# A change to a kernel

A Trainium2 kernel in raw Bass. Each change is traced through the code before it is run; then its result is given, and at the end why.

## The inputs

From the reference program:

~~~python
D_MODEL = 1024
BATCH = 1
SEQ = 256
DEPTH = 1
HEAD_DIM = 64
N_HEADS_MOBA = 8
N_HEADS_SB = 8
D_MOBA = N_HEADS_MOBA * HEAD_DIM
D_SB = N_HEADS_SB * HEAD_DIM
D_MIX = D_MOBA + D_SB
MOBA_BLOCK = 256
MOBA_TOPK = 3
MOBA_Q_CHUNK = 128
SB_Q_BLOCK = 128
REL_BUCKETS = 32
REL_MAX_DIST = 128
PEER_HEADS = 8
PEER_N_KEYS = 128
PEER_N_EXPERTS = PEER_N_KEYS * PEER_N_KEYS
PEER_D_KEY = 256
PEER_TOPK = 16
PEER_TOKEN_CHUNK = 128
PLE_DIM = 256
EPS = 1e-6
kernel_name = "hybrid_moba_stickbreak_peer_layer"
_drawn_inputs = setup_inputs
def setup_inputs(seed: int = 0) -> dict:
    key = jax.random.key(seed)
    ks = jax.random.split(key, 20)
    f = jnp.float32
    nrm = lambda k, shape, s: jax.random.normal(k, shape, f) * s
    gain = lambda k, shape: 1.0 + 0.05 * jax.random.normal(k, shape, f)
    return {
        "x": nrm(ks[0], (BATCH, SEQ, D_MODEL), 1.0),
        "p": nrm(ks[1], (DEPTH, BATCH, SEQ, PLE_DIM), 1.0),
        "rel_bias": nrm(ks[2], (REL_BUCKETS, N_HEADS_MOBA), 0.5),
        "attn_norm": gain(ks[3], (DEPTH, D_MODEL)),
        "w_in": nrm(ks[4], (DEPTH, D_MODEL, 3 * D_MIX), D_MODEL ** -0.5),
        "q_norm": gain(ks[5], (DEPTH, HEAD_DIM)),
        "k_norm": gain(ks[6], (DEPTH, HEAD_DIM)),
        "out_norm_moba": gain(ks[7], (DEPTH, D_MOBA)),
        "out_norm_sb": gain(ks[8], (DEPTH, D_SB)),
        "w_out": nrm(ks[9], (DEPTH, D_MIX, D_MODEL), D_MIX ** -0.5),
        "ffn_norm": gain(ks[10], (DEPTH, D_MODEL)),
        "peer_query": nrm(ks[11], (DEPTH, D_MODEL, PEER_HEADS, PEER_D_KEY), D_MODEL ** -0.5),
        "peer_sub_keys": nrm(ks[12], (DEPTH, 2, PEER_N_KEYS, PEER_D_KEY // 2), (PEER_D_KEY // 2) ** -0.5),
        "peer_u": nrm(ks[13], (DEPTH, PEER_N_EXPERTS, D_MODEL), D_MODEL ** -0.5),
        "peer_v": nrm(ks[14], (DEPTH, PEER_N_EXPERTS, D_MODEL), PEER_HEADS ** -0.5),
        "ple_norm": gain(ks[15], (DEPTH, D_MODEL)),
        "w_ple_gate": nrm(ks[16], (DEPTH, D_MODEL, D_MODEL), D_MODEL ** -0.5),
        "w_ple": nrm(ks[17], (DEPTH, PLE_DIM, D_MODEL), PLE_DIM ** -0.5),
    }
def setup_inputs(seed=0):
    import zlib
    import numpy as np
    out = dict(_drawn_inputs(seed))
    spreads = {}
    factors = {'ple_norm': 8.0}
    for name, (base, spread) in spreads.items():
        noise = np.random.default_rng([zlib.crc32(name.encode()), seed]).standard_normal(out[name].shape)
        drawn = base * np.exp(spread * noise) if base else spread * noise
        out[name] = __import__('jax').numpy.asarray(drawn.astype(out[name].dtype))
    for name, factor in factors.items():
        out[name] = (out[name] * factor).astype(out[name].dtype)
    return out
~~~

## The kernel

This version passes the check below. Parts that the changes do not touch are left out, as marked.

~~~python
from contextlib import ExitStack
import numpy as np
import concourse.bass as bass
from concourse import mybir
P = 128
SEQ = 256
D = 1024
DC = D // P
TT = SEQ // P
HD = 64
NH = 8
REL = 32
# ... lines 13 to 17 left out
EPS = 1e-6
SCALE = HD ** -0.5
GW = 512
# ... lines 21 to 34 left out
Q_M, K_M, Q_S, K_S, V_M, V_S = range(6)
OUT0, QUERY0, N_GROUPS = 6, 8, 12
def layer_program(nc, x, p_t, rel_bias, bucket_onehot, consts, gains, qk_gain, w_in, w_out, w_query,
# ... lines 38 to 41 left out
    with ctx:
# ... lines 43 to 48 left out
        ZONE = at
        BIG = ZONE + 4 * 13312
# ... lines 51 to 54 left out
        xt_hi = tile("xt_hi", [P, DC, SEQ], where["xt_hi"], f32r)
        xt_lo = tile("xt_lo", [P, DC, SEQ], where["xt_lo"], f32r)
        cst = tile("cst", [P, 5, P], where["cst"])
        gain = tile("gain", [P, 4, DC], where["gains"])
        qkg = tile("qkg", [P, 2], where["qkg"])
        stats = tile("stats", [P, 192], where["stats"])
        ident, neg_tri, neg_ones, iota = cst[:, 0, :], cst[:, 1, :], cst[:, 2, :], cst[:, 3, :]
        flip = cst[:, 4, :]
        w_raw = tile("w_raw", [P, 2, DC, GW], BIG)
        w_hi = tile("w_hi", [P, 2, DC, GW], BIG + 4 * 8192, f32r)
        w_lo = tile("w_lo", [P, 2, DC, GW], BIG + 4 * 16384, f32r)
        UP = BIG + 4 * 24576
        bias = tile("bias", [P, NH, SEQ], UP)
        skew = tile("skew", [P, NH, SEQ], UP + 4 * 6144)
        v_all = tile("v_all", [P, TT, 2 * NH * HD], UP + 4 * 2048)
        qk_nat = tile("qk_nat", [P, TT, 2 * NH, HD], UP + 4 * 4096)
        o_nat = tile("o_nat", [P, TT, D], UP + 4 * 4096)
# ... lines 72 to 96 left out
        xs_end = tile("xs_end", [P, TT, D], BIG + 4 * 21504)
        sig = tile("sig", [P, 4, 512], BIG + 4 * 24576)
# ... lines 99 to 102 left out
        sb_sp = tile("sb_sp", [P, 2, 1536], ZONE + 4 * 5120)
        sb_w = tile("sb_w", [P, 2, 1536], ZONE + 4 * 8192)
        qkt_m = tile("qkt_m", [P, 8, SEQ], ZONE + 4 * 11264)
        xs = tile("xs", [P, TT, D], ZONE + 4 * 5120)
# ... lines 107 to 116 left out
        t_hi = tile("t_hi", [P, RING, D], ZONE + 4 * 7168, f32r)
        o = ZONE + 4 * 11264
        pick_t = tile("pick_t", [P, 3, SEQ], o); o += 4 * 768
        sk = tile("sk", [P, 2, N_KEYS], o); o += 4 * 256
        pick = tile("pick", [P, TT, 2, P], o); o += 4 * 512
        gate = tile("gate", [P, TT, PH, TOPK], o); o += 4 * 256
# ... lines 123 to 138 stand in the diff
        group_out = sem("group_out")
        qk_mean, qk_root, qk_normed = sem("qk_mean"), sem("qk_root"), sem("qk_normed")
        qkt_done, qkt_out = sem("qkt_done"), sem("qkt_out")
        z_done, z_softplus, sp_added, sp_masked = sem("z_done"), sem("z_softplus"), sem("sp_added"), sem("sp_masked")
        z_read, cum_done, w_exp, w_masked = sem("z_read"), sem("cum_done"), sem("w_exp"), sem("w_masked")
        qk_done, qk_biased, s_shifted, s_exp = sem("qk_done"), sem("qk_biased"), sem("s_shifted"), sem("s_exp")
        pt_done, pt_out, pv_done, pv_out = sem("pt_done"), sem("pt_out"), sem("pv_done"), sem("pv_out")
        spv_done, spv_out = sem("spv_done"), sem("spv_out")
        h1_ready, query_ready, sk_loaded = sem("h1_ready"), sem("query_ready"), sem("sk_loaded")
        s_done, s_out = sem("s_done"), sem("s_out")
        t_loaded = [sem(f"t_loaded{q}") for q in range(RING)]
        t_hi_ready, t_lo_ready, t_lo_pool = sem("t_hi_ready"), sem("t_lo_ready"), sem("t_lo_pool")
        halves_done, ones_ready, late_used = sem("halves_done"), sem("ones_ready"), sem("late_used")
        table_row = sem("table_row")
        hid_done, gelu_done = sem("hid_done"), sem("gelu_done")
        hit_ready, hit_used = sem("hit_ready"), sem("hit_used")
        hit_eq = sem("hit_eq")
        gate_shifted, gate_exp, picks_ready = sem("gate_shifted"), sem("gate_exp"), sem("picks_ready")
        pick_t_done, pick_t_out = sem("pick_t_done"), sem("pick_t_out")
        hot_i_diff, hot_i_square = sem("hot_i_diff"), sem("hot_i_square")
        hot_i_ready, hot_j_ready, gates_done, gated = (sem("hot_i_ready"), sem("hot_j_ready"), sem("gates_done"),
                                                       sem("gated"))
        g_hi_ready, g_lo_ready, v_used = sem("g_hi_ready"), sem("g_lo_ready"), sem("v_used")
        wg_loaded, wp_loaded, wg_hi_ready, wg_lo_ready = sem("wg_loaded"), sem("wp_loaded"), sem("wg_hi_ready"), sem("wg_lo_ready")
# ... lines 163 to 196 stand in the diff
            sp.wait_ge(tab_stored, 16)
            sp.dma_start(skew[:, :, :], bass.AP(table, 0, [[1, P], [TAB, NH], [1, SEQ]])).then_inc(bias_loaded, 16)
            for n in range(2, N_GROUPS):
                load_group(n)
                if n == 9:
                    sp.wait_ge(spv_out, 2)
                    sp.wait_ge(pv_out, 2)
                    sp.dma_start(sk[:, :, :], subkeys_t).then_inc(sk_loaded, 16)
                    for q in range(RING):
                        sp.dma_start(t_raw[:, q, :], u_chunks[q]).then_inc(t_loaded[q], 16)
# ... lines 207 to 209 left out
            with sp.Fori(1, N_KEYS // RING) as i:
                for q in range(RING):
                    sp.wait_ge(hid_done, RING * i + q - RING + 1)
# ... lines 213 to 216 left out
            def v_loads(first, last, gate_weights):
                with sp.Fori(first, last) as i:
# ... lines 219 to 222 left out
                    for q in range(RING):
                        sp.wait_ge(v_used, RING * i + q - RING + 1)
                        load_chunk(v_chunks, q, RING * i + q)
            v_loads(1, 12, False)
            sp.wait_ge(g_lo_ready, 32)
            v_loads(12, 20, True)
            v_loads(20, 23, False)
            sp.wait_ge(g_lo_ready, 82)
# ... lines 231 to 240 stand in the diff
            def link(ins):
                steps[0] += 1
# ... lines 243 to 297 stand in the diff
                nc.scalar.activation(qkt_m[:, 2 * b:2 * b + 2, :].rearrange("p a b -> p (a b)"), bank[b][:, :],
                                     ACT.Copy, scale=qkg[:, b // 2:b // 2 + 1]).then_inc(qkt_out, 1)
            split_group(4)
            out_of_psum(K_S)
            split_group(5)
            for e in range(2):
                act.wait_ge(z_done, e + 1)
                for b in range(3):
                    src = bank[3 * e + b][:, :]
# ... lines 307 to 318 stand in the diff
            for e in range(2):
                act.wait_ge(cum_done, e + 1)
                for b in range(3):
                    nc.scalar.activation(sb_w[:, e, 512 * b:512 * (b + 1)], bank[3 * e + b][:, :], ACT.Exp,
                                         scale=SCALE).then_inc(w_exp, 1)
            act.wait_ge(s_shifted, 2)
            nc.scalar.activation(s1[:, :, :], s1[:, :, :], ACT.Exp).then_inc(s_exp, 1)
            for b in range(6):
                act.wait_ge(pt_done, b + 1)
# ... lines 328 to 351 stand in the diff
            split_group(11)
            query_part(2)
            def table_hi(q, count):
                act.wait_ge(t_loaded[q % RING], 16 * count)
                nc.scalar.activation(t_hi[:, q % RING, :], t_raw[:, q % RING, :], ACT.Copy).then_inc(t_hi_ready, 1)
# ... lines 357 to 395 left out
            def gated_hi(k, n):
                src = slots[:, bass.ds(n, 1), :].rearrange("p o t -> p (o t)")
# ... lines 398 to 408 left out
            def gate_weights_hi(c):
                act.wait_ge(wg_loaded, 16 * DC)
                at = bass.ds(c, 1)
                nc.scalar.activation(wg_hi[:, at, :], wg_raw[:, at, :], ACT.Copy).then_inc(wg_hi_ready, 1)
# ... lines 413 to 419 left out
            nc.scalar.activation(wp_hi[:, :, :], wp_raw[:, :, :], ACT.Copy).then_inc(ple_hi, 1)
            nc.scalar.activation(pt_hi[:, :, :], pt_raw[:, :, :], ACT.Copy).then_inc(ple_hi, 1)
            with act.Fori(24, N_KEYS // RING - 1) as i:
                for q in range(RING):
                    v_step(q, i)
                gate_weights_hi(i - 24)
# ... lines 426 to 437 stand in the diff
            def link(ins):
                steps[0] += 1
# ... lines 440 to 476 stand in the diff
            for tt in range(TT):
                link(nc.vector.tensor_tensor(square[:, :, :], qk_nat[:, tt, :, :], qk_nat[:, tt, :, :], ALU.mult))
                link(nc.vector.tensor_reduce(QSS[:, 16 * tt:16 * tt + 16], square[:, :, :], AX.X, ALU.add))
            nc.vector.tensor_scalar(QSS, QSS, 1.0 / HD, EPS, ALU.mult, ALU.add).then_inc(qk_mean, 1)
            dve.wait_ge(qk_root, 1)
            link(nc.vector.reciprocal(QRSTD, QRSTD))
            for tt in range(TT):
                r = QRSTD[:, 16 * tt:16 * tt + 16].unsqueeze(2).to_broadcast([P, 2 * NH, HD])
                nc.vector.tensor_tensor(qk_nat[:, tt, :, :], qk_nat[:, tt, :, :], r, ALU.mult).then_inc(qk_normed, 1)
# ... lines 486 to 495 stand in the diff
                for e in range(2):
                    a, b = first + e, first + e + 2 * n - 1
                    ins = nc.vector.scalar_tensor_tensor(
                        out=dst[:, a:b:2, :], in0=bank[6 + e][:, :].rearrange("p (a b) -> p a b", a=n), scalar=SCALE,
                        in1=bias[:, a:b:2, s_from:SEQ], op0=ALU.mult, op1=ALU.add)
                ins.then_inc(qk_biased, 1)
            def shifted(tt, s, mx):
                dve.wait_ge(qk_biased, [1, 3][tt])
                link(nc.vector.tensor_reduce(mx, s[:, :, :], AX.X, ALU.max))
                n = [P, SEQ][tt]
                nc.vector.tensor_tensor(s[:, :, :], s[:, :, :], mx.unsqueeze(2).to_broadcast([P, NH, n]),
                                        ALU.subtract).then_inc(s_shifted, 1)
            biased(0, s0, 0, 4, P)
            biased(1, s1, 0, 2, 0)
# ... lines 510 to 515 stand in the diff
                link(nc.vector.reciprocal(SUM[:, 8 * tt:8 * tt + 8], SUM[:, 8 * tt:8 * tt + 8]))
            split_group(7)
            for tt in range(TT):
                dve.wait_ge(pv_done, tt + 1)
                r = SUM[:, 8 * tt:8 * tt + 8].unsqueeze(2).to_broadcast([P, NH, HD])
# ... lines 521 to 536 stand in the diff
            def table_lo(q, count):
                dve.wait_ge(t_hi_ready, count)
                nc.vector.tensor_tensor(t_lo[:, q % RING, :], t_raw[:, q % RING, :],
                                        t_hi[:, q % RING, :].bitcast(f32), ALU.subtract).then_inc(t_lo_ready, 1)
            table_lo(0, 1)
            dve.wait_ge(s_out, 8)
            def top16(jobs):
# ... lines 544 to 556 left out
                first = each(lambda src, v, i, rest: nc.vector.max(v[:, 0:8], src))
# ... lines 558 to 560 left out
                last = after(second, lambda src, v, i, rest: nc.vector.max_index(i[:, 8:16], v[:, 8:16], rest))
                dve.wait_ge(dve_step, last[-1])
            def halves(tt, g):
                top16([(scores[:, tt, g + k, :], top_v[:, tt, g + k, :], top_i[:, tt, g + k, :], rest[:, k, 0:P])
                       for k in range(2)])
            def pairs_of(tt):
# ... lines 567 to 569 left out
                for a, n, m in BLOCKS:
                    ins = nc.vector.tensor_tensor(
# ... lines 572 to 650 left out
            def gated_set(b, s):
                dve.wait_ge(gates_done, s + 1)
                dst = slots[:, :, bass.ds(4 * s, 4)]
                nc.vector.tensor_tensor(dst, dst, bank[b][:, :].rearrange("p (t j) -> p j t", t=4),
                                        ALU.mult).then_inc(gated, 1)
            def late_gelu(q, n, count):
                dve.wait_ge(gelu_done, n + 1)
                dve.wait_ge(gated, count)
                dst = slots[:, bass.ds(n, 1), :].rearrange("p o t -> p (o t)")
# ... lines 660 to 683 left out
            def gated_lo(k, n):
                dve.wait_ge(g_hi_ready, n + 1)
                src = slots[:, bass.ds(n, 1), :].rearrange("p o t -> p (o t)")
# ... lines 687 to 694 left out
            def gate_weights_lo(c):
                dve.wait_ge(wg_hi_ready, c + 1)
                at = bass.ds(c, 1)
                nc.vector.tensor_tensor(wg_lo[:, at, :], wg_raw[:, at, :], wg_hi[:, at, :].bitcast(f32),
                                        ALU.subtract).then_inc(wg_lo_ready, 1)
# ... lines 700 to 707 left out
                v_step(q, N_KEYS // RING - 1, skip=(RING, RING + 1))
            gate_weights_lo(DC - 1)
            dve.wait_ge(v_used, N_KEYS)
            for tt in range(TT):
# ... lines 712 to 719 stand in the diff
                nc.vector.tensor_tensor(sig[:, u, :], sig[:, u, :], bank[4 + u][:, :],
                                        ALU.mult).then_inc(sig_used, 1)
                dve.wait_ge(sig_used, u + 1)
                nc.vector.tensor_tensor(h[:, tt, 512 * q:512 * q + 512], h[:, tt, 512 * q:512 * q + 512],
                                        sig[:, u, :], ALU.add).then_inc(y_ready, 1)
        @block.gpsimd
        def _(pool):
# ... lines 727 to 785 left out
            nc.gpsimd.tensor_tensor(wp_lo[:, :, :], wp_raw[:, :, :], wp_hi[:, :, :].bitcast(f32),
                                    ALU.subtract).then_inc(ple_lo, 1)
            nc.gpsimd.tensor_tensor(pt_lo[:, :, :], pt_raw[:, :, :], pt_hi[:, :, :].bitcast(f32),
                                    ALU.subtract).then_inc(ple_lo, 1)
# ... lines 790 to 804 stand in the diff
                    mm(dst, ah, bh, start=(c == 0), stop=False)
# ... lines 806 to 833 stand in the diff
            for b in range(4):
                mm(bank[b][:, :], flip, skew[:, 2 * b:2 * b + 2, :].rearrange("p a b -> p (a b)"), start=True,
                   stop=True).then_inc(flip_done, 1)
            pe.wait_ge(group_out, 2)
            columns_group(Q_S, 4)
# ... lines 839 to 846 left out
            pe.wait_ge(group_out, 4)
            columns_group(K_S, 6)
            pe.wait_ge(qkt_out, 4)
            pe.wait_ge(group_out, 8)
            for e in range(2):
                r = slice(HD * e, HD * (e + 1))
                for i in range(4):
                    mm(bank[3 * e + i // 2][:, 256 * (i % 2):256 * (i % 2) + 256], qkt_s[r, 4 + i, 0:P], qkt_s[r, i, :],
                       start=(i % 2 == 0), stop=True, skip_group_check=True)
                for i in range(4):
# ... lines 857 to 866 stand in the diff
                width = P * (tt + 1)
                for i in range(n):
                    for e in range(2):
                        hh = first + 2 * i + e
                        rows = slice(HD * e, HD * (e + 1))
                        ins = mm(bank[6 + e][:, width * i:width * (i + 1)], qkt_m[rows, hh // 2, P * tt:P * (tt + 1)],
                                 qkt_m[rows, 4 + hh // 2, 0:width], start=True, stop=True)
# ... lines 874 to 899 left out
            pe.wait_ge(pt_out, 2)
            for hh in range(NH):
                ins = mm(bank[6][:, HD * hh:HD * (hh + 1)], probs_t[:, hh // 4, P * (hh % 4):P * (hh % 4 + 1)],
                         v_all[:, 0, HD * hh:HD * (hh + 1)], start=True, stop=True)
            ins.then_inc(pv_done, 1)
            for hh in range(NH):
                if hh % 2 == 0:
                    pe.wait_ge(pt_out, 3 + hh // 2)
                place = (2 + hh // 2) % 4
                for ss in range(2):
                    c = 256 * (hh % 2) + P * ss
# ... lines 911 to 941 stand in the diff
                tt, g0 = u // 4, 4 * (u % 4)
                b = [0, 1, 2, 3, 6, 7, 0, 1][u]
                if u >= 6:
                    pe.wait_ge(s_out, u - 5)
                t = slice(P * tt, P * (tt + 1))
# ... lines 947 to 998 left out
            def expert_sum(q, i, first=False):
# ... lines 1000 to 1004 left out
                for tt in range(TT):
                    t = slice(P * tt, P * (tt + 1))
                    for w in range(2):
                        d = slice(512 * w, 512 * (w + 1))
                        dst = bank[2 * tt + w][:, :]
# ... lines 1010 to 1020 left out
            pe.wait_ge(ple_lo, 2)
            for u in range(4):
                tt, q = u // 2, u % 2
                t, d = slice(P * tt, P * (tt + 1)), slice(512 * q, 512 * (q + 1))
# ... lines 1025 to 1035 stand in the diff
def bucket_table():
    dist = 255 - np.arange(TAB)
    n = np.maximum(dist, 0)
    exact = REL // 2
# ... lines 1040 to 1052 left out
def kernel(**inputs):
# ... lines 1054 to 1056 left out
    w_in = by_group(a["w_in"][0])[[0, 1, 3, 4, 2, 5]]
# ... lines 1058 to 1084 left out
~~~

## The check

Each version is built for the chip and then run in the instruction-level simulator with its race detector on. The run must end, and the outputs must be finite and agree with the reference within bounds. A version can fail by a data race, a semaphore race, a deadlock, NaN or inf, wrong values, a read of memory that it has not written, or a refusal by the build. The simulator fills memory that was never written with NaN and refuses most reads of bytes that still belong to an earlier tile. The race detector takes semaphore waits and drains, with what follows from them, as order. Queue order serves between TensorE's matmuls and transposes, except in the row-tile case below; on another engine it does not order a compute instruction's write after an earlier compute instruction's read, whatever the distance. It also counts as data races, when nothing orders them, two engines on one PSUM bank and 32-partition quadrant, reads included; two matmuls from different row tiles of one tiling mode into one bank and quadrant; and two Pool instructions in which different Q7 cores both read or both write the same 16 partitions, the cores being counted from each operand's start partition. A wait on an engine's compute instruction covers its earlier compute instructions. Most reads of SBUF or PSUM bytes last written under another tensor's name are refused, padding included.

## Change 1, to the kernel above

~~~diff
--- before.py
+++ after.py
@@ -123,16 +123,27 @@
         assert o <= BIG
         bank = [ctx.enter_context(nc.psum_tensor(f"bank{b}", [P, 512], f32)) for b in range(8)]
         table = nc.dram_tensor("bias_table", (NH, TAB), f32, kind="Internal")
+        def xt_half(k, c):
+            return half(c // 2 + (4 if k == 2 else 0), c % 2)
+        def end_t(tt, c):
+            return bank[2 * tt + c // 4][:, P * (c % 4):P * (c % 4 + 1)]
+        def out_bank(g, part, tt):
+            return [6, 4, 0, 2][2 * g + part] + tt
         def half(b, j):
             return bank[b][:, 256 * j:256 * (j + 1)]
         def sem(name):
             return ctx.enter_context(nc.semaphore(name))
-        x_loaded, small_loaded, tab_loaded = sem("x_loaded"), sem("small_loaded"), sem("tab_loaded")
+        small_loaded, tab_loaded = sem("small_loaded"), sem("tab_loaded")
+        x_loaded = [sem(f"x_loaded{tt}") for tt in range(TT)]
         tab_made, tab_copied = sem("tab_made"), sem("tab_copied")
         tab_stored, bias_loaded = sem("tab_stored"), sem("bias_loaded")
         flip_done, bias_ready = sem("flip_done"), sem("bias_ready")
         w_loaded = [sem("w_loaded0"), sem("w_loaded1")]
         w_hi_ready, w_lo_ready, w_used = sem("w_hi_ready"), sem("w_lo_ready"), sem("w_used")
+        w0_loaded = [sem(f"w0_loaded{b}") for b in range(4)]
+        w0_hi_ready, w0_lo_ready = sem("w0_hi_ready"), sem("w0_lo_ready")
+        v_tile_done, v_out = sem("v_tile_done"), sem("v_out")
+        out_done = sem("out_done")
         squares_done, mean_ready, root_ready = sem("squares_done"), sem("mean_ready"), sem("root_ready")
         xs_ready, xt_done, xt_hi_ready, xt_lo_ready = (sem("xs_ready"), sem("xt_done"), sem("xt_hi_ready"),
                                                        sem("xt_lo_ready"))
@@ -163,34 +174,43 @@
         ple_hi, ple_lo, ple_done = sem("ple_hi"), sem("ple_lo"), sem("ple_done")
         h2_ready, gate_done, sig_ready, sig_used, y_ready, stored = (
             sem("h2_ready"), sem("gate_done"), sem("sig_ready"), sem("sig_used"), sem("y_ready"), sem("stored"))
+        end_t_done, end_hi_ready, end_lo_ready, end_rstd_ready = (sem("end_t_done"), sem("end_hi_ready"),
+                                                                  sem("end_lo_ready"), sem("end_rstd_ready"))
         act_step, dve_step, pool_step = sem("act_step"), sem("dve_step"), sem("pool_step")
         block = ctx.enter_context(nc.Block())
         def u_lo(q, i):
             return (t_lo_pool, (RING - 1) * i + q) if q else (t_lo_ready, i + 1)
         v_lo = N_KEYS // RING + 1 - LEAD
+        def used(n):
+            if n < OUT0:
+                return w_used, n + 1
+            return (out_done, 4 * (n - OUT0 + 1)) if n < QUERY0 else (w_used, n + 1 - (QUERY0 - OUT0))
         def w_source(n):
             if n < OUT0:
                 return w_in[n]
             return w_out[n - OUT0] if n < QUERY0 else w_query[n - QUERY0]
-        SS, RSTD = stats[:, 0:4], stats[:, 4:8]
         QSS, QRSTD = stats[:, 8:40], stats[:, 40:72]
         MX0, MX1, SUM = stats[:, 72:80], stats[:, 80:88], stats[:, 88:104]
         GSUM = stats[:, 104:120]
-        MS = stats[:, 120:124]
+        def norm_stats(k):
+            return (stats[:, 120 + 12 * k + 4 * q:124 + 12 * k + 4 * q] for q in range(3))
         @block.sync
         def _(sp):
             for tt in range(TT):
-                sp.dma_start(h[:, tt, :], x[tt * P:(tt + 1) * P, :]).then_inc(x_loaded, 16)
+                sp.dma_start(h[:, tt, :], x[tt * P:(tt + 1) * P, :]).then_inc(x_loaded[tt], 16)
             sp.dma_start(cst[:, :, :], consts).then_inc(small_loaded, 16)
             sp.dma_start(gain[:, :, :], gains).then_inc(small_loaded, 16)
+            for b in range(4):
+                sp.dma_start(w_raw[:, 0, 2 * b:2 * b + 2, :], w_in[0, :, 2 * b:2 * b + 2, :]).then_inc(w0_loaded[b], 16)
             sp.dma_start(qkg[:, :], qk_gain).then_inc(small_loaded, 16)
             sp.dma_start(tab_in[:, 0:TAB], bucket_onehot).then_inc(tab_loaded, 16)
             sp.dma_start(tab_in[0:REL, TAB:TAB + NH], rel_bias).then_inc(tab_loaded, 16)
             def load_group(n):
-                if n >= 2:
-                    sp.wait_ge(w_lo_ready, n - 1)
+                if n == 2:
+                    sp.wait_ge(w0_lo_ready, 4)
+                elif n > 2:
+                    sp.wait_ge(w_lo_ready, n - 2)
                 sp.dma_start(w_raw[:, n % 2, :, :], w_source(n)).then_inc(w_loaded[n % 2], 16)
-            load_group(0)
             load_group(1)
             sp.wait_ge(tab_copied, 1)
             sp.dma_start(table.ap(), tab_out[:, :]).then_inc(tab_stored, 16)
@@ -231,10 +251,12 @@
             sp.dma_start(wp_raw[:, :, :], w_ple).then_inc(wp_loaded, 16)
             sp.dma_start(pt_raw[:, :, :], p_t).then_inc(wp_loaded, 16)
             v_loads(23, N_KEYS // RING, False)
-            for tt in range(TT):
-                sp.wait_ge(y_ready, 2 * (tt + 1))
-                sp.dma_start(out[tt * P:(tt + 1) * P, :], h[:, tt, :]).then_inc(stored, 16)
-            sp.wait_ge(stored, 16 * TT)
+            for u in range(4):
+                tt, q = u // 2, u % 2
+                sp.wait_ge(y_ready, u + 1)
+                sp.dma_start(out[tt * P:(tt + 1) * P, 512 * q:512 * (q + 1)], h[:, tt, 512 * q:512 * (q + 1)]
+                             ).then_inc(stored, 16)
+            sp.wait_ge(stored, 16 * 4)
         @block.scalar
         def _(act):
             steps = [0]
@@ -243,55 +265,57 @@
                 ins.then_inc(act_step, 1)
                 act.wait_ge(act_step, steps[0])
             def split_group(n):
-                act.wait_ge(w_loaded[n % 2], 16 * (n // 2 + 1))
+                act.wait_ge(w_loaded[n % 2], 16 * ((n + 1) // 2))
                 if n >= 2:
-                    act.wait_ge(w_used, n - 1)
+                    act.wait_ge(*used(n - 2))
                 nc.scalar.activation(w_hi[:, n % 2, :, :], w_raw[:, n % 2, :, :], ACT.Copy).then_inc(w_hi_ready, 1)
-            def norm(k, src, halves, xs=xs):
-                n = D // halves
-                for tt in range(TT):
-                    for q in range(halves):
-                        c = tt * halves + q
-                        nc.scalar.activation(xs[:, tt, q * n:(q + 1) * n], src[:, tt, q * n:(q + 1) * n], ACT.Square,
-                                             accum_out=SS[:, c:c + 1]).then_inc(squares_done, 1)
-                act.wait_ge(mean_ready, k + 1)
-                nc.scalar.activation(RSTD[:, 0:TT * halves], MS[:, 0:TT * halves], ACT.Sqrt).then_inc(root_ready, 1)
-            def transposed_hi(k):
-                for b in range(4):
-                    act.wait_ge(xt_done, 4 * k + b + 1)
-                    for c in (2 * b, 2 * b + 1):
-                        ins = nc.scalar.activation(xt_hi[:, c, :], half(b, c % 2), ACT.Copy, scale=gain[:, k, c:c + 1])
-                    ins.then_inc(xt_hi_ready, 1)
+            def squares(k, c, tt, src, dump):
+                ss = list(norm_stats(k))[0]
+                nc.scalar.activation(dump, src, ACT.Square, accum_out=ss[:, c:c + 1]).then_inc(squares_done, 1)
+            def root(k, first, last):
+                _, ms, rstd = norm_stats(k)
+                nc.scalar.activation(rstd[:, first:last], ms[:, first:last], ACT.Sqrt).then_inc(root_ready, 1)
+            def transposed_hi(k, b):
+                act.wait_ge(xt_done, 4 * k + b + 1)
+                for c in (2 * b, 2 * b + 1):
+                    ins = nc.scalar.activation(xt_hi[:, c, :], xt_half(k, c), ACT.Copy, scale=gain[:, k, c:c + 1])
+                ins.then_inc(xt_hi_ready, 1)
             def out_of_psum(n):
-                act.wait_ge(w_used, n + 1)
+                act.wait_ge(*used(n))
                 b = 4 if n in (Q_M, Q_S) else 6
                 for q in range(2):
                     if n in (Q_M, K_M):
                         dst = qk_nat[:, q, NH * n:NH * (n + 1), :].rearrange("p a b -> p (a b)")
-                    elif n in (Q_S, K_S):
+                    else:
                         g = 4 * (n - Q_S) + 2 * q
                         dst = qkt_s[:, g:g + 2, :].rearrange("p a b -> p (a b)")
-                    else:
-                        dst = v_all[:, q, 512 * (n - V_M):512 * (n - V_M + 1)]
                     nc.scalar.copy(dst, bank[b + q][:, :]).then_inc(group_out, 1)
-            act.wait_ge(x_loaded, 16 * TT)
-            norm(0, h, 1)
-            split_group(0)
+            nc.scalar.preload_act_table(ACT.Sqrt)
+            for tt in range(TT):
+                act.wait_ge(x_loaded[tt], 16)
+                squares(0, tt, tt, h[:, tt, :], xs[:, tt, :])
+            for tt in range(TT):
+                act.wait_ge(mean_ready, tt + 1)
+                root(0, tt, tt + 1)
             act.wait_ge(small_loaded, 48)
-            transposed_hi(0)
+            for b in range(4):
+                act.wait_ge(w0_loaded[b], 16)
+                nc.scalar.activation(w_hi[:, 0, 2 * b:2 * b + 2, :], w_raw[:, 0, 2 * b:2 * b + 2, :],
+                                     ACT.Copy).then_inc(w0_hi_ready, 1)
+                transposed_hi(0, b)
+            split_group(1)
             act.wait_ge(tab_made, 1)
             nc.scalar.copy(tab_out[:, :], bank[7][0:NH, 0:TAB]).then_inc(tab_copied, 1)
-            split_group(1)
             out_of_psum(Q_M)
             split_group(2)
+            out_of_psum(K_M)
             for b in range(4):
                 act.wait_ge(flip_done, b + 1)
                 nc.scalar.copy(bias[:, 2 * b:2 * b + 2, :].rearrange("p a b -> p (a b)"), bank[b][:, :]).then_inc(
                     bias_ready, 1)
-            out_of_psum(K_M)
+            split_group(3)
             act.wait_ge(qk_mean, 1)
             nc.scalar.activation(QRSTD, QSS, ACT.Sqrt).then_inc(qk_root, 1)
-            split_group(3)
             out_of_psum(Q_S)
             for b in range(4):
                 act.wait_ge(qkt_done, b + 1)
@@ -307,12 +331,12 @@
                     nc.scalar.activation(sb_w[:, e, 512 * b:512 * (b + 1)], src, ACT.Relu, scale=SCALE)
                     ins = nc.scalar.activation(sb_sp[:, e, 512 * b:512 * (b + 1)], src, ACT.Abs, scale=SCALE)
                 link(ins)
+            nc.scalar.activation(sb_sp[:, 0, :], sb_sp[:, 0, :], ACT.Exp, scale=-1.0)
+            link(nc.scalar.activation(sb_sp[:, 1, :], sb_sp[:, 1, :], ACT.Exp, scale=-1.0))
             for e in range(2):
-                link(nc.scalar.activation(sb_sp[:, e, :], sb_sp[:, e, :], ACT.Exp, scale=-1.0))
                 nc.scalar.activation(sb_sp[:, e, :], sb_sp[:, e, :], ACT.Ln, bias=1.0).then_inc(z_softplus, 1)
-            out_of_psum(V_M)
+            nc.scalar.preload_act_table(ACT.Exp)
             split_group(6)
-            out_of_psum(V_S)
             split_group(7)
             act.wait_ge(s_shifted, 1)
             nc.scalar.activation(s0[:, :, :], s0[:, :, :], ACT.Exp).then_inc(s_exp, 1)
@@ -328,24 +352,35 @@
                 if b >= 4:
                     act.wait_ge(pv_done, 1)
                 nc.scalar.copy(probs_t[:, b % 4, :], bank[b][:, :]).then_inc(pt_out, 1)
+            nc.scalar.preload_act_table(ACT.Sqrt)
+            for tt in range(TT):
+                act.wait_ge(pv_out, tt + 1)
+                squares(1, tt, tt, o_nat[:, tt, 0:512], xs[:, tt, 0:512])
             for tt in range(TT):
                 act.wait_ge(spv_done, tt + 1)
-                nc.scalar.copy(o_nat[:, tt, 512:1024], bank[tt][:, :]).then_inc(spv_out, 1)
+                nc.scalar.copy(o_nat[:, tt, 512:1024], bank[4 + tt][:, :]).then_inc(spv_out, 1)
+            for b in range(4):
+                transposed_hi(1, b)
             act.wait_ge(spv_out, 2)
-            act.wait_ge(pv_out, 2)
-            norm(1, o_nat, 2)
-            transposed_hi(1)
-            act.wait_ge(h1_ready, 4)
-            norm(2, h, 1)
+            for tt in range(TT):
+                squares(1, 2 + tt, tt, o_nat[:, tt, 512:1024], xs[:, tt, 512:1024])
+            act.wait_ge(mean_ready, 3)
+            root(1, 0, 4)
             split_group(8)
-            transposed_hi(2)
+            for tt in range(TT):
+                act.wait_ge(h1_ready, 3 + tt)
+                squares(2, tt, tt, h[:, tt, :], xs[:, tt, :])
+                act.wait_ge(mean_ready, 4 + tt)
+                root(2, tt, tt + 1)
+            for b in range(4):
+                transposed_hi(2, b)
             split_group(9)
             def query_part(n):
-                act.wait_ge(w_used, QUERY0 + n + 1)
+                act.wait_ge(*used(QUERY0 + n))
                 for q in range(2):
                     g = 4 * n + 2 * q
                     nc.scalar.copy(query[:, g:g + 2, :].rearrange("p a b -> p (a b)"),
-                                   bank[4 + 2 * (n % 2) + q][:, :]).then_inc(query_ready, 1)
+                                   bank[2 * (n % 2) + q][:, :]).then_inc(query_ready, 1)
             query_part(0)
             split_group(10)
             query_part(1)
@@ -426,12 +461,23 @@
             for q in range(RING):
                 v_step(q, N_KEYS // RING - 1, skip=(RING, RING + 1))
             gate_weights_hi(DC - 1)
-            act.wait_ge(h2_ready, 4)
-            norm(3, h, 1, xs_end)
-            transposed_hi(3)
+            for tt in range(TT):
+                act.wait_ge(end_t_done, tt + 1)
+                for c in range(DC):
+                    ins = nc.scalar.activation(xt_hi[:, c, P * tt:P * (tt + 1)], end_t(tt, c), ACT.Copy,
+                                               scale=gain[:, 3, c:c + 1])
+                ins.then_inc(end_hi_ready, 1)
+            for tt in range(TT):
+                squares(3, tt, tt, h[:, tt, :], xs_end[:, tt, :])
+            act.wait_ge(mean_ready, 6)
+            root(3, 0, 2)
+            nc.scalar.preload_act_table(ACT.Sigmoid)
+            act.wait_ge(end_rstd_ready, 1)
             for u in range(4):
+                tt = u // 2
                 act.wait_ge(gate_done, u + 1)
-                nc.scalar.activation(sig[:, u, :], bank[u][:, :], ACT.Sigmoid).then_inc(sig_ready, 1)
+                nc.scalar.activation(sig[:, u, :], bank[u][:, :], ACT.Sigmoid,
+                                     scale=list(norm_stats(3))[2][:, tt:tt + 1]).then_inc(sig_ready, 1)
         @block.vector
         def _(dve):
             steps = [0]
@@ -440,37 +486,41 @@
                 ins.then_inc(dve_step, 1)
                 dve.wait_ge(dve_step, steps[0])
             def split_group(n):
-                dve.wait_ge(w_hi_ready, n + 1)
+                dve.wait_ge(w_hi_ready, n)
                 nc.vector.tensor_tensor(w_lo[:, n % 2, :, :], w_raw[:, n % 2, :, :],
                                         w_hi[:, n % 2, :, :].bitcast(f32), ALU.subtract).then_inc(w_lo_ready, 1)
-            squares = [0]
-            def norm(k, src, halves, xs=xs):
-                n = D // halves
-                squares[0] += TT * halves
-                dve.wait_ge(squares_done, squares[0])
-                nc.vector.tensor_scalar(MS[:, 0:TT * halves], SS[:, 0:TT * halves], 1.0 / n, EPS, ALU.mult,
+            def mean(k, count, first, last, n):
+                ss, ms, _ = norm_stats(k)
+                dve.wait_ge(squares_done, count)
+                nc.vector.tensor_scalar(ms[:, first:last], ss[:, first:last], 1.0 / n, EPS, ALU.mult,
                                         ALU.add).then_inc(mean_ready, 1)
-                dve.wait_ge(root_ready, k + 1)
-                link(nc.vector.reciprocal(RSTD[:, 0:TT * halves], RSTD[:, 0:TT * halves]))
-                for tt in range(TT):
-                    for q in range(halves):
-                        c = tt * halves + q
-                        ins = nc.vector.tensor_scalar(xs[:, tt, q * n:(q + 1) * n], src[:, tt, q * n:(q + 1) * n],
-                                                      RSTD[:, c:c + 1], None, ALU.mult)
-                    ins.then_inc(xs_ready, 1)
-            def transposed_lo(k):
-                for b in range(4):
-                    dve.wait_ge(xt_hi_ready, 4 * k + b + 1)
-                    for c in (2 * b, 2 * b + 1):
-                        ins = nc.vector.scalar_tensor_tensor(out=xt_lo[:, c, :], in0=half(b, c % 2),
-                                                             scalar=gain[:, k, c:c + 1],
-                                                             in1=xt_hi[:, c, :].bitcast(f32), op0=ALU.mult,
-                                                             op1=ALU.subtract)
-                    ins.then_inc(xt_lo_ready, 1)
+            def inverse(k, count, first, last):
+                rstd = list(norm_stats(k))[2]
+                dve.wait_ge(root_ready, count)
+                return nc.vector.reciprocal(rstd[:, first:last], rstd[:, first:last])
+            def scaled(k, tt):
+                nc.vector.tensor_scalar(xs[:, tt, :], h[:, tt, :], list(norm_stats(k))[2][:, tt:tt + 1], None,
+                                        ALU.mult).then_inc(xs_ready, 1)
+            def transposed_lo(k, b):
+                dve.wait_ge(xt_hi_ready, 4 * k + b + 1)
+                for c in (2 * b, 2 * b + 1):
+                    ins = nc.vector.scalar_tensor_tensor(out=xt_lo[:, c, :], in0=xt_half(k, c),
+                                                         scalar=gain[:, k, c:c + 1],
+                                                         in1=xt_hi[:, c, :].bitcast(f32), op0=ALU.mult,
+                                                         op1=ALU.subtract)
+                ins.then_inc(xt_lo_ready, 1)
             nc.vector.memset(tab_in[REL:REL + 1, TAB:TAB + NH], -1e30).then_inc(table_row, 1)
-            norm(0, h, 1)
-            split_group(0)
-            transposed_lo(0)
+            for tt in range(TT):
+                mean(0, tt + 1, tt, tt + 1, D)
+            for tt in range(TT):
+                link(inverse(0, tt + 1, tt, tt + 1))
+                scaled(0, tt)
+            for b in range(4):
+                dve.wait_ge(w0_hi_ready, b + 1)
+                nc.vector.tensor_tensor(w_lo[:, 0, 2 * b:2 * b + 2, :], w_raw[:, 0, 2 * b:2 * b + 2, :],
+                                        w_hi[:, 0, 2 * b:2 * b + 2, :].bitcast(f32),
+                                        ALU.subtract).then_inc(w0_lo_ready, 1)
+                transposed_lo(0, b)
             split_group(1)
             split_group(2)
             dve.wait_ge(group_out, 4)
@@ -486,10 +536,18 @@
             split_group(3)
             split_group(4)
             split_group(5)
+            def values_out(g):
+                for tt in range(TT):
+                    if tt:
+                        dve.wait_ge(*used(V_M + g))
+                    else:
+                        dve.wait_ge(v_tile_done, g + 1)
+                    nc.vector.tensor_copy(v_all[:, tt, 512 * g:512 * (g + 1)], bank[6 + tt][:, :]).then_inc(v_out, 1)
+            values_out(0)
             for e in range(2):
                 dve.wait_ge(z_softplus, e + 1)
                 nc.vector.tensor_tensor(sb_sp[:, e, :], sb_sp[:, e, :], sb_w[:, e, :], ALU.add).then_inc(sp_added, 1)
-            split_group(6)
+            values_out(1)
             dve.wait_ge(bias_ready, 4)
             def biased(r, dst, first, n, s_from):
                 dve.wait_ge(qk_done, r + 1)
@@ -510,6 +568,7 @@
             shifted(0, s0, MX0)
             biased(2, s1, 4, 2, 0)
             shifted(1, s1, MX1)
+            split_group(6)
             for tt, s in ((0, s0), (1, s1)):
                 dve.wait_ge(s_exp, tt + 1)
                 link(nc.vector.tensor_reduce(SUM[:, 8 * tt:8 * tt + 8], s[:, :, :], AX.X, ALU.add))
@@ -521,16 +580,32 @@
                 nc.vector.tensor_tensor(o_nat[:, tt, 0:512].rearrange("p (a b) -> p a b", a=NH),
                                         bank[6 + tt][:, :].rearrange("p (a b) -> p a b", a=NH), r,
                                         ALU.mult).then_inc(pv_out, 1)
-            norm(1, o_nat, 2)
-            transposed_lo(1)
-            for g in range(2):
-                dve.wait_ge(w_used, OUT0 + g + 1)
-                for tt in range(TT):
-                    nc.vector.tensor_tensor(h[:, tt, 512 * g:512 * g + 512], h[:, tt, 512 * g:512 * g + 512],
-                                            bank[4 + 2 * g + tt][:, :], ALU.add).then_inc(h1_ready, 1)
-            norm(2, h, 1)
+            for b in range(4):
+                transposed_lo(1, b)
+            mean(1, 2 + 4, 0, 4, 512)
+            link(inverse(1, 3, 0, 4))
+            r_out = list(norm_stats(1))[2]
+            def projected(g, tt):
+                for part in range(2):
+                    cols = slice(512 * g, 512 * g + 512)
+                    ins = nc.vector.scalar_tensor_tensor(out=h[:, tt, cols], in0=bank[out_bank(g, part, tt)][:, :],
+                                                         scalar=r_out[:, 2 * part + tt:2 * part + tt + 1],
+                                                         in1=h[:, tt, cols], op0=ALU.mult, op1=ALU.add)
+                    if part == 0:
+                        link(ins)
+                ins.then_inc(h1_ready, 1)
+            dve.wait_ge(*used(OUT0))
+            for tt in range(TT):
+                projected(0, tt)
             split_group(8)
-            transposed_lo(2)
+            for tt in range(TT):
+                dve.wait_ge(out_done, 6 + 2 * tt)
+                projected(1, tt)
+                mean(2, 7 + tt, tt, tt + 1, D)
+                link(inverse(2, 4 + tt, tt, tt + 1))
+                scaled(2, tt)
+            for b in range(4):
+                transposed_lo(2, b)
             split_group(9)
             split_group(10)
             split_group(11)
@@ -712,8 +787,16 @@
                 for q in range(2):
                     nc.vector.tensor_tensor(h[:, tt, 512 * q:512 * q + 512], h[:, tt, 512 * q:512 * q + 512],
                                             bank[2 * tt + q][:, :], ALU.add).then_inc(h2_ready, 1)
-            norm(3, h, 1, xs_end)
-            transposed_lo(3)
+            for tt in range(TT):
+                dve.wait_ge(end_hi_ready, tt + 1)
+                for c in range(DC):
+                    t = slice(P * tt, P * (tt + 1))
+                    ins = nc.vector.scalar_tensor_tensor(out=xt_lo[:, c, t], in0=end_t(tt, c), scalar=gain[:, 3, c:c + 1],
+                                                         in1=xt_hi[:, c, t].bitcast(f32), op0=ALU.mult,
+                                                         op1=ALU.subtract)
+                ins.then_inc(end_lo_ready, 1)
+            mean(3, 10, 0, 2, D)
+            inverse(3, 6, 0, 2).then_inc(end_rstd_ready, 1)
             for u in range(4):
                 tt, q = u // 2, u % 2
                 dve.wait_ge(sig_ready, u + 1)
@@ -790,15 +873,15 @@
         @block.tensor
         def _(pe):
             mm = nc.tensor.matmul
-            def transposes(k, xs=xs):
-                for c in range(DC):
-                    for tt in range(TT):
-                        if c == 0:
-                            pe.wait_ge(xs_ready, TT * k + tt + 1)
-                        ins = nc.tensor.transpose(bank[c // 2][:, 256 * (c % 2) + P * tt:256 * (c % 2) + P * (tt + 1)],
-                                                  xs[:, tt, P * c:P * (c + 1)], ident)
-                    if c % 2:
-                        ins.then_inc(xt_done, 1)
+            def transpose(src, tt, c, dst):
+                return nc.tensor.transpose(dst, src[:, tt, P * c:P * (c + 1)], ident)
+            def transposes(k, count):
+                for tt in range(TT):
+                    pe.wait_ge(xs_ready, count + tt + 1)
+                    for c in range(DC):
+                        ins = transpose(xs, tt, c, xt_half(k, c)[:, P * tt:P * (tt + 1)])
+                        if tt and c % 2:
+                            ins.then_inc(xt_done, 1)
             def three(dst, pairs, last=None):
                 n = len(pairs)
                 for c, ((ah, al), (bh, bl)) in enumerate(pairs):
@@ -806,28 +889,40 @@
                     mm(dst, ah, bl, start=False, stop=False)
                     ins = mm(dst, al, bh, start=False, stop=(c == n - 1))
                 return ins
-            def rows_group(n, b):
-                pe.wait_ge(w_lo_ready, n + 1)
+            def rows_group(n, b, tile_done=None, read=None):
+                pe.wait_ge(w_lo_ready, n)
                 for tt in range(TT):
+                    if read:
+                        pe.wait_ge(read, tt + 1)
                     t = slice(P * tt, P * (tt + 1))
                     ins = three(bank[b + tt][:, :], [((xt_hi[:, c, t], xt_lo[:, c, t]),
                                                       (w_hi[:, n % 2, c, :], w_lo[:, n % 2, c, :])) for c in range(DC)])
+                    if tile_done and tt == 0:
+                        ins.then_inc(tile_done, 1)
                 ins.then_inc(w_used, 1)
             def columns_group(n, b):
-                pe.wait_ge(w_lo_ready, n + 1)
+                pe.wait_ge(w_lo_ready, n)
                 for q in range(4):
                     m = slice(P * q, P * (q + 1))
                     ins = three(half(b + q // 2, q % 2), [((w_hi[:, n % 2, c, m], w_lo[:, n % 2, c, m]),
                                                           (xt_hi[:, c, :], xt_lo[:, c, :])) for c in range(DC)])
                 ins.then_inc(w_used, 1)
             pe.wait_ge(small_loaded, 48)
-            transposes(0)
+            transposes(0, 0)
+            for c in range(DC):
+                if c % 2 == 0:
+                    pe.wait_ge(xt_lo_ready, c // 2 + 1)
+                    pe.wait_ge(w0_lo_ready, c // 2 + 1)
+                for tt in range(TT):
+                    t, dst = slice(P * tt, P * (tt + 1)), bank[4 + tt][:, :]
+                    mm(dst, xt_hi[:, c, t], w_hi[:, 0, c, :], start=(c == 0), stop=False)
+                    mm(dst, xt_hi[:, c, t], w_lo[:, 0, c, :], start=False, stop=False)
+                    ins = mm(dst, xt_lo[:, c, t], w_hi[:, 0, c, :], start=False, stop=(c == DC - 1))
+            ins.then_inc(w_used, 1)
             pe.wait_ge(tab_loaded, 32)
             pe.wait_ge(table_row, 1)
             mm(bank[7][0:NH, 0:TAB], tab_in[:, TAB:TAB + NH], tab_in[:, 0:TAB], start=True, stop=True).then_inc(
                 tab_made, 1)
-            pe.wait_ge(xt_lo_ready, 4)
-            rows_group(Q_M, 4)
             pe.wait_ge(tab_copied, 1)
             rows_group(K_M, 6)
             pe.wait_ge(bias_loaded, 16)
@@ -857,10 +952,9 @@
                     ins = mm(bank[3 * e + 2][:, P * i:P * (i + 1)], qkt_s[r, 4 + i, P:SEQ], qkt_s[r, i, P:SEQ],
                              start=(i == 0), stop=True, skip_group_check=True)
                 ins.then_inc(z_done, 1)
-            rows_group(V_M, 6)
-            pe.wait_ge(group_out, 10)
-            rows_group(V_S, 6)
-            pe.wait_ge(group_out, 12)
+            rows_group(V_M, 6, v_tile_done)
+            rows_group(V_S, 6, v_tile_done, v_out)
+            pe.wait_ge(v_out, 4)
             for r, (tt, first, n) in enumerate(((0, 0, 4), (1, 0, 2), (1, 4, 2))):
                 if r:
                     pe.wait_ge(qk_biased, r)
@@ -911,31 +1005,49 @@
                     ins = mm(bank[7][:, HD * hh:HD * (hh + 1)], probs_t[:, place, c:c + P],
                              v_all[:, ss, HD * hh:HD * (hh + 1)], start=(ss == 0), stop=(ss == 1))
             ins.then_inc(pv_done, 1)
+            pe.wait_ge(pt_out, 6)
             pe.wait_ge(w_masked, 2)
             for tt in range(TT):
                 for hh in range(NH):
                     e, i = hh % 2, hh // 2
                     cols = slice(512 + HD * hh, 512 + HD * (hh + 1))
-                    dst = bank[tt][:, HD * hh:HD * (hh + 1)]
+                    dst = bank[4 + tt][:, HD * hh:HD * (hh + 1)]
                     c = 256 * i + P * tt
                     ins = mm(dst, sb_w[:, e, c:c + P], v_all[:, 0, cols], start=True, stop=(tt == 0))
                     if tt:
                         ins = mm(dst, sb_w[:, e, 1024 + P * i:1024 + P * (i + 1)], v_all[:, 1, cols], start=False,
                                  stop=True)
                 ins.then_inc(spv_done, 1)
-            transposes(1)
-            pe.wait_ge(pv_out, 2)
-            pe.wait_ge(xt_lo_ready, 8)
-            rows_group(OUT0, 4)
-            rows_group(OUT0 + 1, 6)
-            transposes(2)
+            for part, (out_ready, count) in enumerate(((pv_out, 2), (spv_out, 2))):
+                pe.wait_ge(out_ready, count)
+                for c in range(4 * part, 4 * part + 4):
+                    for tt in range(TT):
+                        ins = transpose(o_nat, tt, c, xt_half(1, c)[:, P * tt:P * (tt + 1)])
+                    if c % 2:
+                        ins.then_inc(xt_done, 1)
+            def projection(g, part, tt):
+                pe.wait_ge(xt_lo_ready, 4 + 2 * part + 2)
+                t, k = slice(P * tt, P * (tt + 1)), (OUT0 + g) % 2
+                three(bank[out_bank(g, part, tt)][:, :],
+                      [((xt_hi[:, c, t], xt_lo[:, c, t]), (w_hi[:, k, c, :], w_lo[:, k, c, :]))
+                       for c in range(4 * part, 4 * part + 4)]).then_inc(out_done, 1)
+            pe.wait_ge(w_lo_ready, OUT0)
+            for part in range(2):
+                for tt in range(TT):
+                    projection(0, part, tt)
+            pe.wait_ge(w_lo_ready, OUT0 + 1)
+            for tt in range(TT):
+                for part in range(2):
+                    projection(1, part, tt)
+            pe.wait_ge(h1_ready, 2)
+            transposes(2, TT)
             pe.wait_ge(xt_lo_ready, 12)
             for n in range(4):
                 if n == 0:
                     pe.wait_ge(h1_ready, 4)
                 if n >= 2:
                     pe.wait_ge(query_ready, 2 * (n - 1))
-                columns_group(QUERY0 + n, 4 + 2 * (n % 2))
+                columns_group(QUERY0 + n, 2 * (n % 2))
             pe.wait_ge(sk_loaded, 16)
             pe.wait_ge(query_ready, 8)
             for u in range(8):
@@ -1025,11 +1137,14 @@
                 three(bank[4 + u][:, :], [((pt_hi[:, c, t], pt_lo[:, c, t]), (wp_hi[:, c, d], wp_lo[:, c, d]))
                                           for c in range(PLE // P)]).then_inc(ple_done, 1)
             pe.wait_ge(h2_ready, 4)
-            transposes(3, xs_end)
-            pe.wait_ge(xt_lo_ready, 16)
+            for tt in range(TT):
+                for c in range(DC):
+                    ins = transpose(h, tt, c, end_t(tt, c))
+                ins.then_inc(end_t_done, 1)
             pe.wait_ge(wg_lo_ready, DC)
             for u in range(4):
                 tt, q = u // 2, u % 2
+                pe.wait_ge(end_lo_ready, tt + 1)
                 t, d = slice(P * tt, P * (tt + 1)), slice(512 * q, 512 * (q + 1))
                 three(bank[u][:, :], [((xt_hi[:, c, t], xt_lo[:, c, t]), (wg_hi[:, c, d], wg_lo[:, c, d]))
                                       for c in range(DC)]).then_inc(gate_done, 1)
~~~

### Trace

1. Hunks in order.
 - Helpers `xt_half`, `end_t`, `out_bank`; `x_loaded` becomes two semaphores; new `w0_*`, `v_tile_done`, `v_out`, `out_done`, `end_*`.
 - `used(n)`; SS/RSTD/MS become `norm_stats(k)` at stats columns 120 + 12k.
 - Sync: group 0 weights load in four pieces; `load_group` waits shift by one; output stores become four.
 - Scalar: `norm` is split into `squares`/`root`; table preloads are added; V groups leave the engine; the final norm moves into the sigmoid scale.
 - Vector: `mean`, `inverse`, `scaled`, `values_out`, `projected`, per-tile end split.
 - Tensor: transposes run tt-outer; Q_M runs c-outer; the output projection is split in halves with late scaling; query banks 0..3; end transposes read raw `h`.

2. Stats space: k=3 covers 120+36=156 to 167, inside `[P, 192]`. GSUM ends at 120. Closed.

3. `small_loaded` reaches 48 from cst, gain and qkg. PE and Act both wait 48, the full sum. `w0_loaded[b]` has one DMA each. Closed.

4. Split-group counts. `w_loaded[n%2]` waits `16*((n+1)//2)`: n=1 gives 16 (first load on slot 1); n=2 gives 16 (group 0 no longer uses slot 0's semaphore); n=3 gives 32. `w_lo_ready` after group n is n. Sync n=3 waits 1, meaning group 1's lo is done, hence its hi too. n=2 waits `w0_lo_ready` 4. `rows_group` waits n. For OUT0=6, waiting 6 is right; OUT0+1 waits 7. Vector order is 1,2,3,4,5,6,7,8..11, and Act's is the same. Closed.

5. `used`: w_used rises once for each of groups 0..5, then queries. QUERY0=8 gives 8+1-2=7: correct. `used(6)` = out_done 4, `used(7)` = out_done 8. PE issues out_done four per group. `split_group(8)` on Act waits `used(6)`; `split_group(9)` waits out_done 8; 10 waits w_used 7. The PE order of group use is Q_M, K_M, Q_S, K_S, V_M, V_S. Vector's w_lo write follows w_hi_ready, which follows that wait. Closed.

6. First norm. Act waits `x_loaded[tt]`, squares into `xs[:, tt]`. Vector mean(0, tt+1), Act root, Vector reciprocal linked, `scaled` writes xs after root, which follows the squares. xs_ready is 1, 2. PE transposes both tiles; xt_done rises only on tt=1, odd c, four times. For b, `xt_half(0,c)` is bank c//2, banks 0..3. PE writes bank 0 in tt=1 c=0,1, then increments; Act reads bank 0 while PE writes bank 1. Closed. In this norm Act reads nothing that the Sqrt writes. Act's wait on mean_ready covers `ms`.

7. Q_M c-outer: bank 4+tt, each bank one group at a time; two groups are in different banks, so start clears nothing of the other. Waits c//2+1 on both lo semaphores. xt_lo covers hi through the vector wait. Closed.
   Does tab_made in bank 7 collide? K_M at 6,7 waits tab_copied. `transposed_lo(0)` reads banks 0..3 only; the flips write banks 0..3 after K_M, which waits w_lo_ready 1, issued by Vector after transposed_lo. Closed.

8. Q_S on bank 4: PE waits group_out 2 (Q_M out). Act's order is out_of_psum(Q_M), split 2, K_M, bias copies. K_M copy waits w_used 2, satisfied before the flips. `flip_done` follows `bias_loaded`, from `tab_copied`, which Act issues earlier. Sync's skew DMA precedes load_group(2). Split 2 on Act comes before the flips and needs load 2, which sits behind tab_stored, bound to tab_copied: issued earlier by Act. No cycle. Split 3 waits w_used 2. Fine.
   Vector: split 1, split 2, waits group_out 4, square etc. Act now does split 3 before waiting qk_mean. Fine. qkt transposes lie in left-out lines 839-846, apparently on banks 0..3.

9. V groups. `rows_group(V_M, 6, v_tile_done)`: banks 6,7 after group_out 8 (K_S copied). Vector `values_out(0)` copies bank 6 upon v_tile_done 1, while PE writes bank 7. V_S waits v_out 1 before bank 6, v_out 2 before bank 7. Next scores wait v_out 4. w_lo_ready 5: Vector did split 5 before values_out(0). Split 4 on Act needs used(2), w_used 3; split 5 needs used(3). Act's split 6 needs used(4)=5, after softplus. Vector order: values_out(0), z_softplus, values_out(1), biased, then split 6. Sync load 8 waits w_lo_ready 6, later. No cycle: z_softplus needs z_done, which precedes V_M in PE.
   v_all at UP+4*2048 occupies 2*1024 words, ending at 4096, where qk_nat starts. Its former writer was Act; PE readers of v_all come after v_out 4. Does anyone read v_all's bytes earlier? The qk norm uses qk_nat. bias is words 0..2047. Closed.

10. Softplus: Exp of e=0 unlinked, Exp of e=1 linked; a wait on the second covers the first. Ln reads both. Closed. Relu into sb_w precedes Abs, which is linked.

11. spv moves to banks 4,5, after `pt_out` 6 (Act copied banks 0..5) and w_masked 2. Act's cum reads of banks precede. Places: PT in banks 0..5 left by pt_out 6. Closed. o_nat[512:1024] is written by Act over qk_nat's memory, same as earlier. Vector writes o_nat[0:512] at pv_out. qk_nat's last reader is the PE transposes before qkt_done; the order existed through later waits.

12. `squares(1, tt)` on Act writes `xs[:, tt, 0:512]`, ZONE+5120 words to 7168, overlapping sb_sp (5120..8192). Are sb_sp reads done? PE reads sb_sp for cum; pv_out is from Vector after pv_done, which PE issues after cum in queue order. Closed. Second halves of xs: after spv_done by PE. s0/s1 lie elsewhere or are already read. Does xs overlap sb_w (from 8192)? No.
   Question: is xs read under a stale tile? It is only dumped there. In norm 2, `squares(2)` writes xs after squares 1 on the same engine: write after write on Act, xs dump against dump. Act waits h1_ready 3, which comes after Vector's mean(1, 6) on squares_done 6, so the earlier squares are finished and known. Norm 1's dump against norm 0's: PE reads long ago. Closed.

13. Output transposes. k=1: `half(c//2, c%2)`, banks 0..3. Part 0 (c 0..3) writes banks 0,1 after pv_out 2. Banks 0..3 were read by Act, pt_out 6. Part 1 waits spv_out 2. Act: squares(1) for moba, spv copies, then `transposed_hi(1,b)` for all b: needs xt_done 5..8; b=2 needs spv_out, issued before. Closed. PE reads o_nat; gain[k=1] applied; rstd deferred, linear per row, and part columns match out_norm sections: c 0..3 moba, ss columns 0,1; sb columns 2,3. `projected` uses `2*part+tt`. Correct.
    Mean(1, 6, 0, 4, 512): squares_done totals 2+4=6. mean_ready: 1,2 then 3. Root counts 1,2,3. Closed.

14. Projection banks: out_bank g0: part0 6,7; part1 4,5; g1: part0 0,1; part1 2,3. Bank 6,7 held pv, read before pv_out 2. Banks 4,5 held spv, read before spv_out 2. Part 0 waits xt_lo_ready 6. Group 1 writes banks 0..3 read by transposed_hi/lo(1): projection(0, part 1) waited xt_lo_ready 8, so all are read. Closed.
    Vector waits out_done 4, then projected(0,0),(0,1): h1_ready 1,2. Group 1 order tt0 part0, part1 → out_done 6, tt1 → 8. `projected(1,tt)` waits 6+2tt. Right. The two adds are linked.
    Act `squares(2,tt)` waits h1_ready 3+tt: h tile tt complete. `mean(2, 7+tt)`: squares_done 7, 8. mean_ready 4, 5; root 4, 5. No deadlock: Act split 8 waits out_done 4 and load 8, which waits w_lo_ready 6; Vector split 8 precedes tile work. Fine.
    `scaled` writes xs after Act squares; xs_ready 3, 4.

15. transposes(2): `xt_half(2,c)` is bank 4+c//2, banks 4..7; last read by projected(0), guarded by h1_ready 2. xt_hi write for k=2 against PE reads of group 1: xt_done 9 follows. `xt_done` 4k+b+1 = 9. Good. Queries write banks 0..3 after h1_ready 4. n=2 waits query_ready 2 for banks 0,1; Act copies `2*(n%2)+q`. Scores then use banks 0,1,2,3,6,7 after query_ready 8; banks 6,7 read by transposed_lo before xt_lo_ready 12. Closed.

16. End. PE waits h2_ready 4, transposes raw h into banks 0..3; Vector read these before h2_ready. `end_t(tt,c)` is bank 2tt + c//4. Act reads tile 0 in banks 0,1 after end_t_done 1 while PE writes 2,3. Vector reads after end_hi_ready. Gate u=0 writes bank 0 after end_lo_ready 1; u=2 waits 2. Closed. ple_done in banks 4..7 is untouched.
    Act squares(3) reads h after end_t_done (h2_ready transitively). xs_end dump at BIG+21504 words: 2048 words, up to 23552, same region as before. Its earlier users are left out; formerly written after h2_ready 4, which end_t_done still implies. mean_ready 6, squares_done 10, root 6: counts agree. Sigmoid waits end_rstd_ready. The scale pointer is `[P,1]`, legal. Raw h precision: hi/lo split scales fine. ple_norm enlarged by 8 scales both parts and only enlarges absolute split error proportionately, as before.
    Vector's final `h` add waits sig_used u+1, after gate_done/sig_ready. Act squares(3) reads h; the wait sig_ready covers it. PE's read of h: Vector waited end_hi_ready 2. Output stores are per quarter with y_ready u+1. Closed.

17. Preloads emit a table choice only; `preload_act_table` is a builder call whose legality the printed lines do not refute. Riskiest new access: PE reusing banks 0..3 for group 1, closed by `pe.wait_ge(xt_lo_ready, 4 + 2 * part + 2)`. The forecast is a pass, with residual risk in left-out lines.

Verdict before the run: it passes the check (chance of passing: 78 in 100).

### Result

The version passed the check.

## Why change 1 passed

A near version failed with a data race:

~~~text
PsumBankConflict: PSUM bank conflict (core 0): DVE READ(bank1) and the earlier PE WRITE(bank1) both use PSUM bank 1, partitions 0-31, and nothing orders them: the earlier instruction is PE instruction #651 and engine DVE is only synchronized with PE instructions through #647.
Prior Instruction I-3237 :  PE Matmult out=[dt.float32@bank1_set+256:[[512, 128], [1, 128]]] in=[dt.float32@cst_52_set:[[640, 128], [1, 128]], dt.float32@xs_96_set+384:[[2048, 128], [1, 128]]] start_tensor_calc=True stop_tensor_calc=True is_transpose=True tile_size=(128, 128) tile_position=(0, 0) 
[cut]
~~~

From that version to this one (the hunks that bear on the fault; 3 others are left out):

~~~diff
--- before.py
+++ after.py
@@ -124,4 +124,6 @@
         bank = [ctx.enter_context(nc.psum_tensor(f"bank{b}", [P, 512], f32)) for b in range(8)]
         table = nc.dram_tensor("bias_table", (NH, TAB), f32, kind="Internal")
+        def xt_half(k, c):
+            return half(c // 2 + (4 if k == 2 else 0), c % 2)
         def end_t(tt, c):
             return bank[2 * tt + c // 4][:, P * (c % 4):P * (c % 4 + 1)]
@@ -277,5 +279,5 @@
                 act.wait_ge(xt_done, 4 * k + b + 1)
                 for c in (2 * b, 2 * b + 1):
-                    ins = nc.scalar.activation(xt_hi[:, c, :], half(b, c % 2), ACT.Copy, scale=gain[:, k, c:c + 1])
+                    ins = nc.scalar.activation(xt_hi[:, c, :], xt_half(k, c), ACT.Copy, scale=gain[:, k, c:c + 1])
                 ins.then_inc(xt_hi_ready, 1)
             def out_of_psum(n):
@@ -379,5 +381,5 @@
                     g = 4 * n + 2 * q
                     nc.scalar.copy(query[:, g:g + 2, :].rearrange("p a b -> p (a b)"),
-                                   bank[4 + 2 * (n % 2) + q][:, :]).then_inc(query_ready, 1)
+                                   bank[2 * (n % 2) + q][:, :]).then_inc(query_ready, 1)
             query_part(0)
             split_group(10)
@@ -503,5 +505,5 @@
                 dve.wait_ge(xt_hi_ready, 4 * k + b + 1)
                 for c in (2 * b, 2 * b + 1):
-                    ins = nc.vector.scalar_tensor_tensor(out=xt_lo[:, c, :], in0=half(b, c % 2),
+                    ins = nc.vector.scalar_tensor_tensor(out=xt_lo[:, c, :], in0=xt_half(k, c),
                                                          scalar=gain[:, k, c:c + 1],
                                                          in1=xt_hi[:, c, :].bitcast(f32), op0=ALU.mult,
@@ -871,13 +874,11 @@
         def _(pe):
             mm = nc.tensor.matmul
-            def transpose(src, tt, c, dst=None):
-                if dst is None:
-                    dst = half(c // 2, c % 2)[:, P * tt:P * (tt + 1)]
+            def transpose(src, tt, c, dst):
                 return nc.tensor.transpose(dst, src[:, tt, P * c:P * (c + 1)], ident)
-            def transposes(count):
+            def transposes(k, count):
                 for tt in range(TT):
                     pe.wait_ge(xs_ready, count + tt + 1)
                     for c in range(DC):
-                        ins = transpose(xs, tt, c)
+                        ins = transpose(xs, tt, c, xt_half(k, c)[:, P * tt:P * (tt + 1)])
                         if tt and c % 2:
                             ins.then_inc(xt_done, 1)
@@ -1039,5 +1040,6 @@
                 for part in range(2):
                     projection(1, part, tt)
-            transposes(TT)
+            pe.wait_ge(h1_ready, 2)
+            transposes(2, TT)
             pe.wait_ge(xt_lo_ready, 12)
             for n in range(4):
@@ -1046,5 +1048,5 @@
                 if n >= 2:
                     pe.wait_ge(query_ready, 2 * (n - 1))
-                columns_group(QUERY0 + n, 4 + 2 * (n % 2))
+                columns_group(QUERY0 + n, 2 * (n % 2))
             pe.wait_ge(sk_loaded, 16)
             pe.wait_ge(query_ready, 8)
~~~

The change makes group 1 of the output projection fill `bank[0]` to `bank[3]` (`out_bank`: 0, 1, 2, 3) and makes norm 2 run tile by tile. Vector executes `scaled(2, 0)`, raising xs_ready to 3, before `projected(1, 1)` has read banks 1 and 3. PE, waiting only for that count, may then transpose tile 0.

In the near version those transposes also went to `half(c // 2, c % 2)`, banks 0 to 3. The message shows it: the PE write is an `is_transpose` into `bank1_set+256` from `xs_96_set+384`, that is c=3 of tile 0. Vector is synchronized only through #647, likely the last matmul of `projection(1, 1, 1)`; the reader is likely `projected(1, 1)`, part 0, since `out_bank(1, 0, 1)` is 1. The message names the engines and bank, not the reading line.

Here `xt_half(2, c)` gives banks 4 to 7, whose last readers are `projected(0, tt)`, before h1_ready 2. The queries move to banks 0 to 3, after `pe.wait_ge(h1_ready, 4)`. The rule, from the message and the PSUM page: two engines on one bank and quadrant need an order.

On a chip. No chip run of this version is shown, and a pass in the simulator leaves that open.

The trace in hindsight. The forecast was right. Step 15 decided it: norm 2's transposes in banks 4 to 7 behind h1_ready 2, queries in 0 to 3 behind h1_ready 4. Step 17 named group 1's reuse of banks 0 to 3 as riskiest; the near run failed one step later, at the transposes after it.

Steps 8 ("apparently on banks 0..3"), 11 (last reader of qk_nat), 12 (cum reads of sb_sp) and 16 (earlier users of xs_end) rest on left-out lines. Step 17 guessed that `preload_act_table` is legal. The pass settles these for the simulator.

To carry over. When a norm is made to run tile by tile, check whether the first tile's signal lets PE write a PSUM bank that Vector still has to read for the second tile.
